# A change to a kernel

A Trainium2 kernel in Tile. Each change is traced through the code before it is run; then its result is given, and at the end why.

## The inputs

From the reference program:

~~~python
D_MODEL = 1024
BATCH = 1
SEQ = 512
DEPTH = 2
BLOCK = 128
HEAD_DIM = 64
N_HEADS_FOX = 16
N_HEADS_DIL = 16
WIDTH_FOX = N_HEADS_FOX * HEAD_DIM
WIDTH_DIL = N_HEADS_DIL * HEAD_DIM
DIL_PATTERNS = ((128, 1), (512, 4), (2048, 16))
N_HEADS_RET = 4
RET_QK_DIM = 256
RET_V_DIM = 512
RET_CHUNK = 128
ROT_BASE = 10000.0
EPS = 1e-6
NEG = -1e30
N_EVEN = (DEPTH + 1) // 2
N_ODD = DEPTH // 2
EVEN_IN = 4 * WIDTH_FOX + N_HEADS_FOX + 4 * WIDTH_DIL
EVEN_MIX = WIDTH_FOX + WIDTH_DIL
ODD_IN = 2 * N_HEADS_RET * RET_QK_DIM + 2 * N_HEADS_RET * RET_V_DIM
ODD_MIX = N_HEADS_RET * RET_V_DIM
kernel_name = "hybrid_fox_dilated_retention_trunk"
f32 = jnp.float32
_drawn_inputs = setup_inputs
def setup_inputs(seed: int = 0) -> dict:
    key = jax.random.key(seed)
    ks = jax.random.split(key, 12)
    x = jax.random.normal(ks[0], (BATCH, SEQ, D_MODEL), f32)
    even_norm = 1.0 + 0.02 * jax.random.normal(ks[1], (N_EVEN, D_MODEL), f32)
    even_w_in = jax.random.normal(ks[2], (N_EVEN, D_MODEL, EVEN_IN), f32) * D_MODEL ** -0.5
    even_b_f = jax.random.uniform(ks[3], (N_EVEN, N_HEADS_FOX), f32, 1.0, 5.0)
    even_w_out = jax.random.normal(ks[4], (N_EVEN, EVEN_MIX, D_MODEL), f32) * EVEN_MIX ** -0.5
    odd_norm = 1.0 + 0.02 * jax.random.normal(ks[5], (N_ODD, D_MODEL), f32)
    odd_w_in = jax.random.normal(ks[6], (N_ODD, D_MODEL, ODD_IN), f32) * D_MODEL ** -0.5
    odd_w_out = jax.random.normal(ks[7], (N_ODD, ODD_MIX, D_MODEL), f32) * ODD_MIX ** -0.5
    final_norm = 1.0 + 0.02 * jax.random.normal(ks[8], (D_MODEL,), f32)
    return {"x": x, "even_norm": even_norm, "even_w_in": even_w_in, "even_b_f": even_b_f,
            "even_w_out": even_w_out, "odd_norm": odd_norm, "odd_w_in": odd_w_in,
            "odd_w_out": odd_w_out, "final_norm": final_norm}
def setup_inputs(seed=0):
    import zlib
    import numpy as np
    out = dict(_drawn_inputs(seed))
    spreads = {}
    factors = {'even_norm': 6.559,
     'final_norm': 8.992,
     'odd_norm': 8.0,
     'odd_w_in': 2.768,
     'odd_w_out': 2.772}
    for name, (base, spread) in spreads.items():
        noise = np.random.default_rng([zlib.crc32(name.encode()), seed]).standard_normal(out[name].shape)
        drawn = base * np.exp(spread * noise) if base else spread * noise
        out[name] = __import__('jax').numpy.asarray(drawn.astype(out[name].dtype))
    for name, factor in factors.items():
        out[name] = (out[name] * factor).astype(out[name].dtype)
    return out
~~~

## The kernel

This version passes the check below. Lines that stand in the diff are not repeated here, as marked.

~~~python
from contextlib import ExitStack
import numpy as np
import concourse.bass as bass
from concourse import mybir
from concourse._compat import with_exitstack
F32 = mybir.dt.float32
F32R = mybir.dt.float32r
AF = mybir.ActivationFunctionType
ALU = mybir.AluOpType
PSUM = bass.MemoryType.PSUM
P = 128
S = 512
D = 1024
KT = D // P
NT = S // P
EPS = 1e-6
MASKED = 1e30
OFF = (0, 128, 384, 768)
OFFT = (0, 512, 896, 1152)
TRI = 1280
def _tables():
    p = np.arange(P)[:, None]
    g = np.arange(S)[None, :]
    ident = np.eye(P, dtype=np.float32)
    d = p - g + 384
    mult = ((d >= 0) & (d <= 128)).astype(np.int64)
    mult += (d >= 0) & (d % 4 == 0)
    mult += (d >= 0) & (d % 16 == 0)
    dil = np.where(mult > 0, -np.log(np.maximum(mult, 1).astype(np.float64)), MASKED).astype(np.float32)
    causal = np.where(np.arange(P)[None, :] <= p, 0.0, MASKED).astype(np.float32)
    half = 128
    inv = (np.float32(1.0) / (np.float32(10000.0) ** np.linspace(0.0, 1.0, half, dtype=np.float32))).astype(np.float32)
    ang = (np.arange(S, dtype=np.float32)[None, :] * inv[:, None]).astype(np.float32)
    rot = np.stack([np.cos(ang.astype(np.float64)), np.sin(ang.astype(np.float64))], axis=1).astype(np.float32)
    lg = np.log1p(-np.power(np.float32(2.0), np.float32(-5.0) - np.arange(4, dtype=np.float32))).astype(np.float32)
    rel = (g - p).astype(np.float64)
    dec = np.where(rel[:, None, :] >= 0,
                   np.exp(lg.astype(np.float64)[None, :, None] * np.maximum(rel, 0.0)[:, None, :]),
                   0.0) / 16.0
    return {"ident": ident, "dil": dil, "causal": causal, "rot": rot, "dec": dec.astype(np.float32)}
@with_exitstack
def trunk(ctx: ExitStack, tc, x, even_norm, even_w_in, even_b_f, even_w_out,
          odd_norm, odd_w_in, odd_w_out, final_norm, ident_d, dil_d, causal_d, rot_d, dec_d, out):
    nc = tc.nc
    pe, act, dve, pool = nc.tensor, nc.scalar, nc.vector, nc.gpsimd
    dma = nc.sync.dma_start
    keep = ctx.enter_context(tc.tile_pool(name="keep", bufs=1))
    wp = ctx.enter_context(tc.tile_pool(name="wp", bufs=3))
    sm = ctx.enter_context(tc.tile_pool(name="sm", bufs=4))
    pp = ctx.enter_context(tc.tile_pool(name="pp", bufs=3, space=PSUM))
    ps_s = ctx.enter_context(tc.tile_pool(name="ps_s", bufs=2, space=PSUM))
    ps_t = ctx.enter_context(tc.tile_pool(name="ps_t", bufs=2, space=PSUM))
    ps_o = ctx.enter_context(tc.tile_pool(name="ps_o", bufs=1, space=PSUM))
    def r32(ap):
        return ap.bitcast(F32)
    xres = keep.tile([P, NT, D], F32, name="xres")
    xT = keep.tile([P, 2, KT, S], F32R, name="xT")
    xsrc = x[0].rearrange("(t p) d -> p t d", p=P)
    for t in range(NT):
# ... lines 60 to 79 stand in the diff
            dve.tensor_tensor(lo, src, r32(hi), ALU.subtract)
# ... lines 81 to 87 stand in the diff
            for k in range(4):
                kt = 4 * q + k
# ... lines 90 to 148 stand in the diff
    with ExitStack() as l0:
        cst = l0.enter_context(tc.tile_pool(name="cst0", bufs=1))
        qp = l0.enter_context(tc.tile_pool(name="qp", bufs=5))
        gp = l0.enter_context(tc.tile_pool(name="gp", bufs=2))
        ap_ = l0.enter_context(tc.tile_pool(name="ap", bufs=4))
        dil = cst.tile([P, S], F32, name="dil")
        dma(out=dil, in_=dil_d)
        causal = cst.tile([P, P], F32, name="causal")
        dma(out=causal, in_=causal_d)
        bf = cst.tile([16, 1], F32, name="bf")
        dma(out=bf, in_=even_b_f.rearrange("o h -> h o"))
        c_th = cst.tile([P, NT, 16], F32, name="c_th")
# ... lines 161 to 167 stand in the diff
            l = cst.tile([P, KT, 16], F32R, name="fwl")
            split(h, l, raw)
# ... lines 170 to 176 stand in the diff
                pe.transpose(zt[:, t, :], z[:, t * P:(t + 1) * P], ident[0:16, 0:16])
            def tl(n):
                return cst.tile([P, NT * 16], F32, tag=n, name=n)
            zz = tl("f_z")
            dve.tensor_copy(zz, zt.rearrange("p t h -> p (t h)"))
            nz = tl("f_nz")
            dve.tensor_scalar(nz, zz, -1.0, None, ALU.mult)
            na = tl("f_na")
            dve.tensor_tensor(na, zz, nz, ALU.min)
            e = tl("f_e")
            act.activation(e, na, AF.Exp)
            den = tl("f_den")
            dve.tensor_scalar(den, e, 2.0, None, ALU.add)
            rec = tl("f_rec")
            dve.reciprocal(rec, den)
            s = tl("f_s")
            dve.tensor_tensor(s, e, rec, ALU.mult)
            s2 = tl("f_s2")
            dve.tensor_tensor(s2, s, s, ALU.mult)
            pol = tl("f_pol")
            dve.tensor_scalar(pol, s2, 1.0 / 21.0, None, ALU.mult)
            for n in (19, 17, 15, 13, 11, 9, 7, 5, 3):
                dve.scalar_tensor_tensor(pol, pol, 1.0 / n, s2, ALU.add, ALU.mult)
            dve.scalar_tensor_tensor(pol, pol, 1.0, s, ALU.add, ALU.mult)
            mz = tl("f_mz")
            dve.tensor_scalar(mz, zz, 0.0, None, ALU.min)
            lf = tl("f_lf")
            dve.scalar_tensor_tensor(lf, pol, -2.0, mz, ALU.mult, ALU.add)
# ... lines 205 to 213 stand in the diff
            for t in range(NT):
# ... lines 215 to 223 stand in the diff
                dma(out=r32(qb[64:128, :, :]), in_=r32(qa[64:128, :, :]))
                dma(out=r32(qb[0:64, 0, :]), in_=r32(qa[64:128, 1, :]))
# ... lines 226 to 333 stand in the diff
        ap1 = l1.enter_context(tc.tile_pool(name="ap1", bufs=2))
        rot = cst.tile([P, 2, S], F32, name="rot")
        dma(out=rot, in_=rot_d)
# ... lines 337 to 411 stand in the diff
    import numpy as _np
    import concourse.bacc as _bacc
    import concourse.tile as _tile
    from concourse import mybir as _mybir
    from concourse.bass_utils import run_bass_kernel_spmd as _run
    nc = _bacc.Bacc("TRN2", target_bir_lowering=False, num_devices=1)
    arrays, args = {}, []
    named = [(name, _np.ascontiguousarray(inputs[name])) for name in _INS] + list(_tables().items())
    for name, a in named:
        arrays[f"in_{name}_dram"] = a
        args.append(nc.dram_tensor(f"in_{name}_dram", a.shape, _mybir.dt.from_np(a.dtype), kind="ExternalInput").ap())
    for i, (shape, dtype) in enumerate(_OUTS):
        dt = _mybir.dt.from_np(_np.dtype(dtype))
        args.append(nc.dram_tensor(f"out_{i}_dram", shape, dt, kind="ExternalOutput").ap())
    with _tile.TileContext(nc) as tc:
        trunk(tc, *args)
    r = _run(nc, [arrays], core_ids=[0])
    got = tuple(r.results[0][f"out_{i}_dram"] for i in range(len(_OUTS)))
    return got[0]
~~~

## The check

Each version is built for the chip and then run in the instruction-level simulator with its race detector on. The run must end, and the outputs must be finite and agree with the reference within bounds. A version can fail by a data race, a semaphore race, a deadlock, NaN or inf, wrong values, a read of memory that it has not written, or a refusal by the build. The simulator fills memory that was never written with NaN and refuses most reads of bytes that still belong to an earlier tile. Tile gives a tile its slot at its first write; tiles of one tag take their slots in the order in which the code first writes them, while other ready work may be reordered; a deadlock over slots is found when the kernel is built.

## Change 1, to the kernel above

~~~diff
--- before.py
+++ after.py
@@ -60,20 +60,26 @@
         dma(out=xres[:, t, :], in_=xsrc[:, t, :])
     ident = keep.tile([P, P], F32, name="ident")
     dma(out=ident, in_=ident_d)
-    eps = keep.tile([P, 1], F32, name="eps")
-    pool.memset(eps, EPS)
     def norm_gain(g_row):
         g = keep.tile([P, D], F32, tag="gain", name="gain")
         dma(out=g, in_=g_row.partition_broadcast(P))
         return g
+    def rstd_of(v):
+        sd = sm.tile([P, 1], F32, tag="sd", name="sd")
+        act.activation(sd, v, AF.Sqrt)
+        r = sm.tile([P, 1], F32, tag="rs", name="rs")
+        dve.reciprocal(r, sd)
+        e = sm.tile([P, 1], F32, tag="re", name="re")
+        dve.scalar_tensor_tensor(e, r, v, r, ALU.mult, ALU.mult)
+        dve.tensor_scalar(e, e, -0.5, 1.5, ALU.mult, ALU.add)
+        dve.tensor_tensor(r, r, e, ALU.mult)
+        return r
     def rms(t, gain, dst):
         ss = sm.tile([P, 1], F32, tag="ss", name="ss")
         act.activation(dst, xres[:, t, :], AF.Square, accum_out=ss)
-        sd = sm.tile([P, 1], F32, tag="sd", name="sd")
-        act.activation(sd, ss, AF.Sqrt, bias=eps, scale=1.0 / D)
-        rs = sm.tile([P, 1], F32, tag="rs", name="rs")
-        dve.reciprocal(rs, sd)
-        dve.scalar_tensor_tensor(dst, xres[:, t, :], rs, gain, ALU.mult, ALU.mult)
+        v = sm.tile([P, 1], F32, tag="var", name="var")
+        dve.tensor_scalar(v, ss, 1.0 / D, EPS, ALU.mult, ALU.add)
+        dve.scalar_tensor_tensor(dst, xres[:, t, :], rstd_of(v), gain, ALU.mult, ALU.mult)
     def split(hi, lo, src, scale=1.0):
         act.activation(hi, src, AF.Copy, scale=scale)
         if scale == 1.0:
@@ -81,7 +87,7 @@
         else:
             dve.scalar_tensor_tensor(lo, src, scale, r32(hi), ALU.mult, ALU.subtract)
     def norm_transpose(t, gain):
-        xn = sm.tile([P, D], F32, tag="xn", name="xn", bufs=2)
+        xn = wp.tile([P, D], F32, tag="raw", name="xn")
         rms(t, gain, xn)
         for q in range(2):
             ps = ps_t.tile([P, 4, P], F32, tag="t", name="ps_xt")
@@ -90,59 +96,125 @@
                 pe.transpose(ps[:, k, :], xn[:, kt * P:(kt + 1) * P], ident)
             dst = xT[:, :, 4 * q:4 * q + 4, t * P:(t + 1) * P]
             split(dst[:, 0], dst[:, 1], ps)
-    def weights(src, deinterleave=False):
-        kt, n = src.shape[0] // P, src.shape[1]
-        raw = wp.tile([P, kt, n], F32, tag="raw", name="w_raw")
-        dma(out=raw, in_=src.rearrange("(k p) c -> p k c", p=P))
-        h = wp.tile([P, kt, n], F32R, tag="wh", name="w_h")
-        l = wp.tile([P, kt, n], F32R, tag="wl", name="w_l")
-        if deinterleave:
-            r = raw.rearrange("p k (f two) -> p k two f", two=2)
-            h4 = h.rearrange("p k (two f) -> p k two f", two=2)
-            l4 = l.rearrange("p k (two f) -> p k two f", two=2)
-            for e in range(2):
-                split(h4[:, :, e], l4[:, :, e], r[:, :, e])
-        else:
-            split(h, l, raw)
-        return h, l
+    plan, loaded, ready = [], [], []
+    def load_next():
+        if plan:
+            src, de = plan.pop(0)
+            raw = wp.tile([P, src.shape[0] // P, src.shape[1]], F32, tag="raw", name="w_raw")
+            dma(out=raw, in_=src.rearrange("(k p) c -> p k c", p=P))
+            loaded.append((raw, de))
+    def split_next():
+        if loaded:
+            raw, de = loaded.pop(0)
+            shape = list(raw.shape)
+            h = wp.tile(shape, F32R, tag="wh", name="w_h")
+            l = wp.tile(shape, F32R, tag="wl", name="w_l")
+            if de:
+                r = raw.rearrange("p k (f two) -> p k two f", two=2)
+                h4 = h.rearrange("p k (two f) -> p k two f", two=2)
+                l4 = l.rearrange("p k (two f) -> p k two f", two=2)
+                for e in range(2):
+                    split(h4[:, :, e], l4[:, :, e], r[:, :, e])
+            else:
+                split(h, l, raw)
+            ready.append((h, l))
+        load_next()
+    def weights():
+        split_next()
+        return ready.pop(0)
+    MM = 0.216
     def three(ps, ah, al, bh, bl, first, last):
         pe.matmul(ps, lhsT=ah, rhs=bh, start=first, stop=False)
         pe.matmul(ps, lhsT=ah, rhs=bl, start=False, stop=False)
         pe.matmul(ps, lhsT=al, rhs=bh, start=False, stop=last)
-    def proj_features(w, c0, deinterleave=False):
-        ps = [pp.tile([P, S], F32, tag="p", name=f"pf{b}") for b in range(2)]
-        for kc in range(2):
-            h, l = weights(w[kc * 512:(kc + 1) * 512, c0:c0 + 256], deinterleave)
-            for b in range(2):
-                for k in range(4):
-                    kt = kc * 4 + k
-                    cs = slice(b * P, (b + 1) * P)
-                    three(ps[b], h[:, k, cs], l[:, k, cs], xT[:, 0, kt, :], xT[:, 1, kt, :],
-                          kt == 0, kt == KT - 1)
-        return ps
-    def proj_tokens(w, c0):
-        ps = [pp.tile([P, 2, 256], F32, tag="p", name=f"pt{b}") for b in range(2)]
-        for kc in range(2):
-            h, l = weights(w[kc * 512:(kc + 1) * 512, c0:c0 + 256])
-            for t in range(NT):
-                for k in range(4):
-                    kt = kc * 4 + k
-                    ts_ = slice(t * P, (t + 1) * P)
-                    three(ps[t // 2][:, t % 2, :], xT[:, 0, kt, ts_], xT[:, 1, kt, ts_], h[:, k, :], l[:, k, :],
-                          kt == 0 and t % 2 == 0, kt == KT - 1 and t % 2 == 1)
-        return ps
-    def out_proj(yh, yl, w, r0, nk):
-        for cq in range(2):
-            ws = [weights(w[r0 + 256 * i:r0 + 256 * (i + 1), cq * 512:(cq + 1) * 512]) for i in range(nk // 2)]
-            for t in range(NT):
-                ps = pp.tile([P, 512], F32, tag="p", name="po")
-                for k in range(nk):
-                    h, l = ws[k // 2]
-                    ts_ = slice(t * P, (t + 1) * P)
-                    three(ps, yh[:, k, ts_], yl[:, k, ts_], h[:, k % 2, :], l[:, k % 2, :], k == 0, k == nk - 1)
-                xr = xres[:, t, cq * 512:(cq + 1) * 512]
-                dve.tensor_tensor(xr, ps, xr, ALU.add)
-    win = even_w_in[0]
+    def proj_features(w, c0, done, deinterleave=False):
+        chunks = [(w[kc * 512:(kc + 1) * 512, c0:c0 + 256], deinterleave) for kc in range(2)]
+        def work():
+            ps = [pp.tile([P, S], F32, tag="p", name=f"pf{b}") for b in range(2)]
+            for kc in range(2):
+                h, l = weights()
+                for b in range(2):
+                    for k in range(4):
+                        kt = kc * 4 + k
+                        cs = slice(b * P, (b + 1) * P)
+                        three(ps[b], h[:, k, cs], l[:, k, cs], xT[:, 0, kt, :], xT[:, 1, kt, :],
+                              kt == 0, kt == KT - 1)
+                        if kt == KT - 1:
+                            done(b, ps[b])
+                        yield 3 * MM
+        return chunks, work(), 48 * MM
+    def proj_tokens(w, c0, done):
+        chunks = [(w[kc * 512:(kc + 1) * 512, c0:c0 + 256], False) for kc in range(2)]
+        def work():
+            ps = [pp.tile([P, 2, 256], F32, tag="p", name=f"pt{b}") for b in range(2)]
+            for kc in range(2):
+                h, l = weights()
+                for t in range(NT):
+                    for k in range(4):
+                        kt = kc * 4 + k
+                        ts_ = slice(t * P, (t + 1) * P)
+                        three(ps[t // 2][:, t % 2, :], xT[:, 0, kt, ts_], xT[:, 1, kt, ts_], h[:, k, :], l[:, k, :],
+                              kt == 0 and t % 2 == 0, kt == KT - 1 and t % 2 == 1)
+                        if kt == KT - 1 and t % 2 == 1:
+                            done(t // 2, ps[t // 2])
+                        yield 1.5 * MM
+        return chunks, work(), 48 * MM
+    def out_proj(y, w, r0, nk, by_tile=None):
+        nc_ = nk // 2
+        chunks = [(w[r0 + 256 * i:r0 + 256 * (i + 1), cq * 512:(cq + 1) * 512], False)
+                  for cq in range(2) for i in range(nc_)]
+        def one(t, cq, ws):
+            yh, yl = y()
+            ps = pp.tile([P, 512], F32, tag="p", name="po")
+            for k in range(nk):
+                h, l = ws[k // 2]
+                ts_ = slice(t * P, (t + 1) * P)
+                three(ps, yh[:, k, ts_], yl[:, k, ts_], h[:, k % 2, :], l[:, k % 2, :], k == 0, k == nk - 1)
+                if k == nk - 1:
+                    xr = xres[:, t, cq * 512:(cq + 1) * 512]
+                    dve.tensor_tensor(xr, ps, xr, ALU.add)
+                yield 3 * MM
+        def work():
+            if by_tile is None:
+                for cq in range(2):
+                    ws = [weights() for _ in range(nc_)]
+                    for t in range(NT):
+                        yield from one(t, cq, ws)
+            else:
+                ws = [[weights() for _ in range(nc_)] for cq in range(2)]
+                for t in range(NT):
+                    for cq in range(2):
+                        yield from one(t, cq, ws[cq])
+                    by_tile(t)
+        return chunks, work(), 24 * nk * MM
+    def interleave(steps, fillers):
+        total = sum(f[2] for f in fillers)
+        spent, n = 0.0, len(steps)
+        flow = (c for f in fillers for c in f[1])
+        for i, step in enumerate(steps):
+            step()
+            while spent < total * (i + 1) / n - 0.3:
+                c = next(flow, None)
+                if c is None:
+                    break
+                spent += c
+        for _ in flow:
+            pass
+    win, win1 = even_w_in[0], odd_w_in[0]
+    late, R = {}, []
+    for hd in range(4):
+        r = dict(hd=hd)
+        qk = [proj_features(win1, c0 + 256 * hd, lambda b, ps, r=r, n=n: late["rotate"](r, n)(b, ps), True)
+              for n, c0 in (("k", 1024), ("q", 0))]
+        v, g = ([proj_tokens(win1, c0 + 512 * hd + 256 * c, lambda b, ps, r=r, n=n, c=c: late[n](r, c)(b, ps))
+                 for c in range(2)] for n, c0 in (("v", 2048), ("g", 4096)))
+        r["proj"] = v + g + qk if hd == 0 else qk + g + v
+        r["out"] = out_proj(lambda r=r: r["y"], odd_w_out[0], 512 * hd, 4,
+                            by_tile=(lambda t: late["final"](t)) if hd == 3 else None)
+        R.append(r)
+    fillers1 = R[0]["proj"] + [f for n in range(4) for f in (([R[n - 1]["out"]] if n else [])
+                                                             + (R[n + 1]["proj"] if n < 3 else []))] + [R[3]["out"]]
+    plan1 = [c for f in fillers1 for c in f[0]]
     gain0 = norm_gain(even_norm[0])
     for t in range(NT):
         norm_transpose(t, gain0)
@@ -161,7 +233,7 @@
         c_dram = l0.enter_context(tc.tile_pool(name="cdram", bufs=1, space=bass.MemoryType.DRAM)).tile(
             [16, S], F32, name="c_dram")
         def forget_gates():
-            c_hs = ap_.tile([16, S], F32, tag="bias", name="c_hs", bufs=1)
+            c_hs = ap_.tile([16, S], F32, tag="bias", name="c_hs", bufs=3)
             raw = cst.tile([P, KT, 16], F32, name="fw")
             dma(out=raw, in_=win[:, 4096:4112].rearrange("(k p) c -> p k c", p=P))
             h = cst.tile([P, KT, 16], F32R, name="fwh")
@@ -170,7 +242,7 @@
             pf = pp.tile([P, S], F32, tag="p", name="pfa")
             for kt in range(KT):
                 three(pf[0:16, :], h[:, kt, :], l[:, kt, :], xT[:, 0, kt, :], xT[:, 1, kt, :], kt == 0, kt == KT - 1)
-            z = ap_.tile([16, S], F32, tag="y", name="fz", bufs=1)
+            z = ap_.tile([16, S], F32, tag="cs", name="fz", bufs=2)
             act.activation(z, pf[0:16, :], AF.Identity, bias=bf, scale=1.0)
             zt = ps_t.tile([P, NT, 16], F32, tag="t", name="ps_zt")
             for t in range(NT):
@@ -205,9 +277,9 @@
             lt = ps_t.tile([16, S], F32, tag="t", name="ps_lt")
             for t in range(NT):
                 pe.transpose(lt[:, t * P:(t + 1) * P], lf[:, t * 16:(t + 1) * 16], ident)
-            lfs = ap_.tile([16, S], F32, tag="tmp", name="lfs", bufs=1)
+            lfs = ap_.tile([16, S], F32, tag="bias", name="lfs", bufs=3)
             dve.tensor_copy(lfs, lt)
-            zero = ap_.tile([16, S], F32, tag="cs", name="zero16", bufs=1)
+            zero = ap_.tile([16, S], F32, tag="cs", name="zero16", bufs=2)
             pool.memset(zero, 0.0)
             dve.tensor_tensor_scan(c_hs, lfs, zero, 0.0, ALU.add, ALU.add)
             ct = ps_t.tile([P, NT, 16], F32, tag="t", name="ps_ct")
@@ -215,9 +287,19 @@
                 pe.transpose(ct[:, t, :], c_hs[:, t * P:(t + 1) * P], ident[0:16, 0:16])
             dve.tensor_scalar(c_th, ct, -1.0, None, ALU.mult)
             dma(out=c_dram, in_=c_hs)
-        def qk_heads(ps, is_q):
-            res = []
-            if is_q:
+        def evac_k(store):
+            def done(b, ps):
+                ka = qp.tile([P, S], F32R, tag="k", name="ka", bufs=6)
+                kb = qp.tile([P, S], F32R, tag="k", name="kb", bufs=6)
+                kl = qp.tile([P, S], F32R, tag="kl", name="kl", bufs=1)
+                split(ka, kl, ps)
+                dma(out=r32(kb[64:128, :]), in_=r32(kl[64:128, :]))
+                dma(out=r32(kb[0:64, :]), in_=r32(ka[64:128, :]))
+                dma(out=r32(ka[64:128, :]), in_=r32(kl[0:64, :]))
+                store.extend([ka, kb])
+            return done
+        def evac_q(store):
+            def done(b, ps):
                 qa = qp.tile([P, 2, S], F32R, tag="q", name="qa")
                 qb = qp.tile([P, 2, S], F32R, tag="q", name="qb")
                 split(qa[:, 0, :], qa[:, 1, :], ps, scale=-0.125)
@@ -226,108 +308,157 @@
                 dma(out=r32(qb[0:64, 1, :]), in_=r32(qa[64:128, 0, :]))
                 dma(out=r32(qa[64:128, 0, :]), in_=r32(qa[0:64, 1, :]))
                 dma(out=r32(qa[64:128, 1, :]), in_=r32(qa[0:64, 0, :]))
-                return qa, qb
-            ka = qp.tile([P, S], F32R, tag="k", name="ka")
-            kb = qp.tile([P, S], F32R, tag="k", name="kb")
-            kl = qp.tile([P, S], F32R, tag="kl", name="kl", bufs=1)
-            split(ka, kl, ps)
-            dma(out=r32(kb[64:128, :]), in_=r32(ka[64:128, :]))
-            dma(out=r32(kb[0:64, :]), in_=r32(kl[64:128, :]))
-            dma(out=r32(ka[64:128, :]), in_=r32(kl[0:64, :]))
-            return ka, kb
-        def group_proj(base):
-            g = {}
-            v = gp.tile([P, NT, 4, P], F32R, tag="v", name="v")
-            for b, ps in enumerate(proj_tokens(win, base["v"])):
+                store.extend([qa, qb])
+            return done
+        def evac_v(store):
+            def done(b, ps):
+                if b == 0:
+                    store.append(gp.tile([P, NT, 4, P], F32R, tag="v", name="v"))
                 src = ps.rearrange("p t (h d) -> p t h d", d=64)
-                vv = v[:, 2 * b:2 * b + 2]
-                for hd in range(4):
-                    hi = slice(0, 64) if hd % 2 == 0 else slice(64, 128)
-                    lo = slice(64, 128) if hd % 2 == 0 else slice(0, 64)
-                    split(vv[:, :, hd, hi], vv[:, :, hd, lo], src[:, :, hd, :])
-            g["v"] = v
-            g["k"] = [t for ps in proj_features(win, base["k"]) for t in qk_heads(ps, False)]
-            g["q"] = [t for ps in proj_features(win, base["q"]) for t in qk_heads(ps, True)]
-            gate = gp.tile([P, 2, S], F32, tag="gate", name="gate")
-            for b, ps in enumerate(proj_features(win, base["g"])):
-                dve.tensor_copy(gate[:, b, :], ps)
-            act.activation(gate, gate, AF.Silu)
-            g["g"] = gate
-            return g
-        def head_attention(q, k, v, hd, bias):
-            st = sm.tile([P, 3, NT], F32, tag="st", name="st")
-            pr = []
-            for i in range(NT):
+                vv = store[0][:, 2 * b:2 * b + 2]
+                split(vv[:, :, 0::2, 0:64], vv[:, :, 0::2, 64:128], src[:, :, 0::2, :])
+                split(vv[:, :, 1::2, 64:128], vv[:, :, 1::2, 0:64], src[:, :, 1::2, :])
+            return done
+        def evac_gate(store):
+            def done(b, ps):
+                if b == 0:
+                    store.append(gp.tile([P, 2, S], F32, tag="gate", name="gate"))
+                dve.tensor_copy(store[0][:, b, :], ps)
+                if b == 1:
+                    act.activation(store[0], store[0], AF.Silu)
+            return done
+        def softmax_block(hs, i):
+            n = P * (i + 1)
+            q, k = hs["q"], hs["k"]
+            ps = ps_s.tile([P, S], F32, tag="s", name="ps_s")
+            qs = slice(i * P, (i + 1) * P)
+            pe.matmul(ps[:, 0:n], lhsT=q[:, 0, qs], rhs=k[:, 0:n], start=True, stop=False)
+            pe.matmul(ps[:, 0:n], lhsT=q[:, 1, qs], rhs=k[:, 0:n], start=False, stop=True)
+            st = sm.tile([P, 3], F32, tag="st", name="st", bufs=8)
+            pi = ap_.tile([P, n], F32, tag=f"p{i}", name="pi", bufs=2)
+            dve.tensor_tensor_reduce(pi[:, 0:n], ps[:, 0:n], hs["bias"](i), 1.0, 3e38, ALU.add, ALU.min,
+                                     st[:, 0:1])
+            act.activation(pi[:, 0:n], pi[:, 0:n], AF.Exp, bias=st[:, 0:1], scale=-1.0, accum_out=st[:, 1:2])
+            dve.reciprocal(st[:, 2:3], st[:, 1:2])
+            pool.tensor_scalar(pi[:, 0:n], pi[:, 0:n], st[:, 2:3], 1.0, ALU.mult, ALU.mult)
+            hs["p"][i] = pi
+        def transpose_block(hs, j):
+            n = S - P * j
+            pt = ps_t.tile([P, S], F32, tag="t", name="ps_pt")
+            for i in range(j, NT):
+                pe.transpose(pt[:, (i - j) * P:(i - j + 1) * P], hs["p"][i][:, j * P:(j + 1) * P], ident)
+            th = ap_.tile([P, S], F32R, tag="pth", name="pth", bufs=3)
+            tl = ap_.tile([P, S], F32R, tag="ptl", name="ptl", bufs=3)
+            split(th[:, 0:n], tl[:, 0:n], pt[:, 0:n])
+            hs["pt"][j] = th, tl
+        def pv_block(hs, j):
+            n = S - P * j
+            if j == 0:
+                hs["o"] = ps_o.tile([P, S], F32, tag="o", name="ps_o")
+            po, v = hs["o"], hs["v"][:, j, hs["hd"], :]
+            th, tl = hs["pt"][j]
+            pe.matmul(po[:, j * P:S], lhsT=v, rhs=th[:, 0:n], start=(j == 0), stop=False)
+            pe.matmul(po[:, j * P:S], lhsT=v, rhs=tl[:, 0:n], start=False, stop=(j == NT - 1))
+        def finish_head(hs):
+            g, (pair, e), po = hs["g"], divmod(hs["hd"], 2), hs["o"]
+            if e == 0:
+                g["y"] = ap_.tile([P, S], F32, tag="y", name="y", bufs=1)
+                g["tmp"] = ap_.tile([P, S], F32, tag="tmp", name="tmp", bufs=1)
+                if pair == 0:
+                    g["yh"] = gp.tile([P, 2, S], F32R, tag="yh", name="yh")
+                    g["yl"] = gp.tile([P, 2, S], F32R, tag="yl", name="yl")
+            y, tmp = g["y"], g["tmp"]
+            stay, move = (slice(0, 64), slice(64, 128)) if e == 0 else (slice(64, 128), slice(0, 64))
+            act.activation(tmp[stay, :], po[move, :], AF.Copy)
+            dve.tensor_tensor(y[stay, :], po[stay, :], tmp[stay, :], ALU.add)
+            if e == 1:
+                pool.tensor_tensor(y, y, g["gate"][0][:, pair, :], ALU.mult)
+                split(g["yh"][:, pair, :], g["yl"][:, pair, :], y)
+        def fox_bias(head):
+            made = {}
+            def make(i):
+                if "cs" not in made:
+                    made["cs"] = ap_.tile([P, S], F32, tag="cs", name="cs", bufs=2)
+                    dma(out=made["cs"], in_=c_dram[head, :].partition_broadcast(P))
                 n = P * (i + 1)
-                ps = ps_s.tile([P, S], F32, tag="s", name="ps_s")
-                qs = slice(i * P, (i + 1) * P)
-                pe.matmul(ps[:, 0:n], lhsT=q[:, 0, qs], rhs=k[:, 0:n], start=True, stop=False)
-                pe.matmul(ps[:, 0:n], lhsT=q[:, 1, qs], rhs=k[:, 0:n], start=False, stop=True)
-                pi = ap_.tile([P, S], F32, tag="p", name="pi")
-                dve.tensor_tensor_reduce(pi[:, 0:n], ps[:, 0:n], bias(i), 1.0, 3e38, ALU.add, ALU.min,
-                                         st[:, 0, i:i + 1])
-                act.activation(pi[:, 0:n], pi[:, 0:n], AF.Exp, bias=st[:, 0, i:i + 1], scale=-1.0,
-                               accum_out=st[:, 1, i:i + 1])
-                dve.reciprocal(st[:, 2, i:i + 1], st[:, 1, i:i + 1])
-                pool.tensor_scalar(pi[:, 0:n], pi[:, 0:n], st[:, 2, i:i + 1], 1.0, ALU.mult, ALU.mult)
-                pr.append(pi)
-            po = ps_o.tile([P, S], F32, tag="o", name="ps_o")
-            for j in range(NT):
-                n = S - P * j
-                pt = ps_t.tile([P, S], F32, tag="t", name="ps_pt")
-                for i in range(j, NT):
-                    pe.transpose(pt[:, (i - j) * P:(i - j + 1) * P], pr[i][:, j * P:(j + 1) * P], ident)
-                th = ap_.tile([P, S], F32R, tag="pth", name="pth", bufs=3)
-                tl = ap_.tile([P, S], F32R, tag="ptl", name="ptl", bufs=3)
-                split(th[:, 0:n], tl[:, 0:n], pt[:, 0:n])
-                pe.matmul(po[:, j * P:S], lhsT=v[:, j, hd, :], rhs=th[:, 0:n], start=(j == 0), stop=False)
-                pe.matmul(po[:, j * P:S], lhsT=v[:, j, hd, :], rhs=tl[:, 0:n], start=False, stop=(j == NT - 1))
-            return po
-        def group_attention(g, bias_of):
-            yh = gp.tile([P, 2, S], F32R, tag="yh", name="yh")
-            yl = gp.tile([P, 2, S], F32R, tag="yl", name="yl")
-            for pair in range(2):
-                y = ap_.tile([P, S], F32, tag="y", name="y", bufs=1)
-                tmp = ap_.tile([P, S], F32, tag="tmp", name="tmp", bufs=1)
-                for e in range(2):
-                    hd = 2 * pair + e
-                    po = head_attention(g["q"][hd], g["k"][hd], g["v"], hd, bias_of(hd))
-                    keep_, move = (slice(0, 64), slice(64, 128)) if e == 0 else (slice(64, 128), slice(0, 64))
-                    act.activation(tmp[keep_, :], po[move, :], AF.Copy)
-                    dve.tensor_tensor(y[keep_, :], po[keep_, :], tmp[keep_, :], ALU.add)
-                pool.tensor_tensor(y, y, g["g"][:, pair, :], ALU.mult)
-                split(yh[:, pair, :], yl[:, pair, :], y)
-            return yh, yl
-        def fox_bias(head):
-            cs = ap_.tile([P, S], F32, tag="cs", name="cs", bufs=1)
-            dma(out=cs, in_=c_dram[head, :].partition_broadcast(P))
-            bias = ap_.tile([P, TRI], F32, tag="bias", name="bias", bufs=1)
-            for i in range(NT):
-                n = P * (i + 1)
-                ct = c_th[:, i, head:head + 1]
-                row = bias[:, OFF[i]:OFF[i] + n]
-                pool.tensor_scalar(row, cs[:, 0:n], 1.0, ct, ALU.mult, ALU.add)
+                row = ap_.tile([P, S], F32, tag="bias", name="bias", bufs=3)
+                pool.tensor_scalar(row[:, 0:n], made["cs"][:, 0:n], 1.0, c_th[:, i, head:head + 1],
+                                   ALU.mult, ALU.add)
                 pool.tensor_tensor(row[:, n - P:n], row[:, n - P:n], causal, ALU.add)
-            return lambda i: bias[:, OFF[i]:OFF[i] + P * (i + 1)]
+                made[i] = row[:, 0:n]
+            return make, made.__getitem__
         def dil_bias(head):
-            return lambda i: dil[:, 384 - P * i:S]
-        groups = []
-        for j in range(4):
-            groups.append((dict(q=4112 + 256 * j, k=5136 + 256 * j, v=6160 + 256 * j, g=7184 + 256 * j),
-                           dil_bias, 0, 1024 + 256 * j))
-        for j in range(4):
-            groups.append((dict(q=256 * j, k=1024 + 256 * j, v=2048 + 256 * j, g=3072 + 256 * j),
-                           fox_bias, 4 * j, 256 * j))
-        for n, (base, bias, h0, r0) in enumerate(groups):
-            if n == 3:
-                forget_gates()
-            g = group_proj(base)
-            yh, yl = group_attention(g, lambda hd: bias(h0 + hd))
-            out_proj(yh, yl, even_w_out[0], r0, 2)
-    win1 = odd_w_in[0]
-    gain1 = norm_gain(odd_norm[0])
-    for t in range(NT):
-        norm_transpose(t, gain1)
+            return (lambda i: None), (lambda i: dil[:, 384 - P * i:S])
+        G = []
+        for base, bias, h0, r0 in (
+                [((4112 + 256 * j, 5136 + 256 * j, 6160 + 256 * j, 7184 + 256 * j), dil_bias, 0, 1024 + 256 * j)
+                 for j in range(4)] +
+                [((256 * j, 1024 + 256 * j, 2048 + 256 * j, 3072 + 256 * j), fox_bias, 4 * j, 256 * j)
+                 for j in range(4)]):
+            g = dict(q=[], k=[], v=[], gate=[], r0=r0, heads=[])
+            cq, ck, cv, cg = base
+            g["proj"] = [proj_tokens(win, cv, evac_v(g["v"])), proj_features(win, cg, evac_gate(g["gate"])),
+                         proj_features(win, ck, evac_k(g["k"])), proj_features(win, cq, evac_q(g["q"]))]
+            g["out"] = out_proj(lambda g=g: (g["yh"], g["yl"]), even_w_out[0], r0, 2)
+            for hd in range(4):
+                make, get = bias(h0 + hd)
+                g["heads"].append(dict(g=g, hd=hd, make=make, bias=get, p={}, pt={}))
+            G.append(g)
+        heads = [h for g in G for h in g["heads"]]
+        def gates():
+            forget_gates()
+            yield 6.0
+        def last_tile(t):
+            if t == 0:
+                late["gain1"] = norm_gain(odd_norm[0])
+            norm_transpose(t, late["gain1"])
+        G[7]["out"] = out_proj(lambda: (G[7]["yh"], G[7]["yl"]), even_w_out[0], G[7]["r0"], 2, by_tile=last_tile)
+        order = []
+        for n in range(8):
+            f = []
+            if n == 2:
+                f.append(([], gates(), 6.0))
+            nxt = G[n + 1]["proj"] if n < 7 else []
+            f += nxt[:1]
+            if n:
+                f.append(G[n - 1]["out"])
+            f += nxt[1:]
+            order.append(f)
+        for f in G[0]["proj"] + [f for fs in order for f in fs] + [G[7]["out"]]:
+            plan.extend(f[0])
+        plan.extend(plan1)
+        def step(hn, k):
+            def go():
+                ahead = 4 * hn + k + 2
+                if ahead < 4 * len(heads) and hn < len(heads):
+                    heads[ahead // 4]["make"](3 - ahead % 4)
+                if hn < len(heads):
+                    hs = heads[hn]
+                    hs["q"], hs["k"] = hs["g"]["q"][hs["hd"]], hs["g"]["k"][hs["hd"]]
+                    hs["v"] = hs["g"]["v"][0]
+                    softmax_block(hs, 3 - k)
+                if 0 <= hn - 1 < len(heads):
+                    transpose_block(heads[hn - 1], k)
+                if k == 0:
+                    if 0 <= hn - 2:
+                        pv_block(heads[hn - 2], 3)
+                        finish_head(heads[hn - 2])
+                elif 0 <= hn - 1 < len(heads):
+                    pv_block(heads[hn - 1], k - 1)
+            return go
+        load_next()
+        load_next()
+        split_next()
+        for f in G[0]["proj"]:
+            for _ in f[1]:
+                pass
+        for n in range(8):
+            steps = [step(hn, k) for hn in range(4 * n, 4 * n + 4) for k in range(4)]
+            if n == 7:
+                steps += [step(32, k) for k in range(4)] + [step(33, 0)]
+            interleave(steps, order[n])
+        for _ in G[7]["out"][1]:
+            pass
     with ExitStack() as l1:
         cst = l1.enter_context(tc.tile_pool(name="cst1", bufs=1))
         hp = l1.enter_context(tc.tile_pool(name="hp", bufs=1))
@@ -337,75 +468,101 @@
         cos, sin = rot[:, 0, :], rot[:, 1, :]
         dec = cst.tile([P, 4, S], F32, name="dec")
         dma(out=dec, in_=dec_d)
-        def rotated(c0, tag):
-            x1, x2 = proj_features(win1, c0, deinterleave=True)
-            hi = hp.tile([P, 2, S], F32R, tag=tag + "h", name=tag + "h", bufs=1)
-            lo = hp.tile([P, 2, S], F32R, tag=tag + "l", name=tag + "l", bufs=1)
-            t = [ap1.tile([P, S], F32, tag=f"rt{i}", name=f"rt{i}", bufs=1) for i in range(4)]
-            dve.tensor_tensor(t[0], x1, cos, ALU.mult)
-            dve.tensor_tensor(t[2], x1, sin, ALU.mult)
-            dve.tensor_tensor(t[1], x2, sin, ALU.mult)
-            dve.tensor_tensor(t[3], x2, cos, ALU.mult)
-            pool.tensor_tensor(t[0], t[0], t[1], ALU.subtract)
-            pool.tensor_tensor(t[2], t[2], t[3], ALU.add)
-            split(hi[:, 0, :], lo[:, 0, :], t[0])
-            split(hi[:, 1, :], lo[:, 1, :], t[2])
-            return hi, lo
-        for hd in range(4):
-            vh = hp.tile([P, NT, S], F32R, tag="vh", name="vh")
-            vl = hp.tile([P, NT, S], F32R, tag="vl", name="vl")
-            for c in range(2):
+        def rotate_done(r, which):
+            def done(b, ps):
+                if b == 0:
+                    r["t"] = [ap1.tile([P, S], F32, tag=f"rt{i}", name=f"rt{i}", bufs=1) for i in range(4)]
+                    dve.tensor_tensor(r["t"][0], ps, cos, ALU.mult)
+                    dve.tensor_tensor(r["t"][2], ps, sin, ALU.mult)
+                    return
+                t = r["t"]
+                hi = hp.tile([P, 2, S], F32R, tag=which + "h", name=which + "h")
+                lo = hp.tile([P, 2, S], F32R, tag=which + "l", name=which + "l")
+                dve.tensor_tensor(t[1], ps, sin, ALU.mult)
+                dve.tensor_tensor(t[3], ps, cos, ALU.mult)
+                pool.tensor_tensor(t[0], t[0], t[1], ALU.subtract)
+                pool.tensor_tensor(t[2], t[2], t[3], ALU.add)
+                split(hi[:, 0, :], lo[:, 0, :], t[0])
+                split(hi[:, 1, :], lo[:, 1, :], t[2])
+                r[which] = hi, lo
+            return done
+        def v_done(r, c):
+            def done(b, ps):
+                if b == 0 and c == 0:
+                    r["v"] = (hp.tile([P, NT, S], F32R, tag="vh", name="vh"),
+                              hp.tile([P, NT, S], F32R, tag="vl", name="vl"))
                 cs = slice(256 * c, 256 * (c + 1))
-                for b, ps in enumerate(proj_tokens(win1, 2048 + 512 * hd + 256 * c)):
-                    split(vh[:, 2 * b:2 * b + 2, cs], vl[:, 2 * b:2 * b + 2, cs], ps)
-            gate = hp.tile([P, NT, S], F32, tag="gate1", name="gate1", bufs=2)
-            for c in range(2):
+                split(r["v"][0][:, 2 * b:2 * b + 2, cs], r["v"][1][:, 2 * b:2 * b + 2, cs], ps)
+            return done
+        def g_done(r, c):
+            def done(b, ps):
+                if b == 0 and c == 0:
+                    r["g"] = hp.tile([P, NT, S], F32, tag="gate1", name="gate1", bufs=2)
                 cs = slice(256 * c, 256 * (c + 1))
-                for b, ps in enumerate(proj_tokens(win1, 4096 + 512 * hd + 256 * c)):
-                    dve.tensor_copy(gate[:, 2 * b:2 * b + 2, cs], ps)
-            act.activation(gate, gate, AF.Silu)
-            kh, kl = rotated(1024 + 256 * hd, "k")
-            qh, ql = rotated(256 * hd, "q")
-            ah = hp.tile([P, TRI], F32R, tag="ah", name="ah")
-            al = hp.tile([P, TRI], F32R, tag="al", name="al")
-            for j in range(NT):
-                n = S - P * j
-                ps = ps_s.tile([P, S], F32, tag="s", name="ps_a")
-                for e in range(2):
-                    three(ps[:, 0:n], kh[:, e, j * P:(j + 1) * P], kl[:, e, j * P:(j + 1) * P],
-                          qh[:, e, j * P:S], ql[:, e, j * P:S], e == 0, e == 1)
-                a = ap1.tile([P, S], F32, tag="a", name="a")
-                dve.tensor_tensor(a[:, 0:n], ps[:, 0:n], dec[:, hd, 0:n], ALU.mult)
-                split(ah[:, OFFT[j]:OFFT[j] + n], al[:, OFFT[j]:OFFT[j] + n], a[:, 0:n])
-            yh = hp.tile([P, 4, S], F32R, tag="y1h", name="y1h")
-            yl = hp.tile([P, 4, S], F32R, tag="y1l", name="y1l")
-            for i in range(NT):
-                po = ps_o.tile([P, S], F32, tag="o", name="ps_r")
-                for j in range(i + 1):
-                    c = OFFT[j] + (i - j) * P
-                    three(po, ah[:, c:c + P], al[:, c:c + P], vh[:, j, :], vl[:, j, :], j == 0, j == i)
-                stt = sm.tile([P, 6], F32, tag="bn", name="bn")
-                dve.bn_stats(stt, po)
-                mv = sm.tile([P, 2], F32, tag="mv", name="mv")
-                dve.bn_aggr(mv, stt)
-                sd = sm.tile([P, 1], F32, tag="sd", name="sd1")
-                act.activation(sd, mv[:, 1:2], AF.Sqrt, bias=eps, scale=1.0)
-                rs = sm.tile([P, 1], F32, tag="rs", name="rs1")
-                dve.reciprocal(rs, sd)
-                yn = ap1.tile([P, S], F32, tag="yn", name="yn")
-                dve.tensor_scalar(yn, po, mv[:, 0:1], rs, ALU.subtract, ALU.mult)
-                pool.tensor_tensor(yn, yn, gate[:, i, :], ALU.mult)
-                pt = ps_t.tile([P, 4, P], F32, tag="t", name="ps_yt")
-                for k in range(4):
-                    pe.transpose(pt[:, k, :], yn[:, k * P:(k + 1) * P], ident)
-                split(yh[:, :, i * P:(i + 1) * P], yl[:, :, i * P:(i + 1) * P], pt)
-            out_proj(yh, yl, odd_w_out[0], 512 * hd, 4)
-    gainf = norm_gain(final_norm)
-    dst = out[0].rearrange("(t p) d -> p t d", p=P)
-    for t in range(NT):
-        o = sm.tile([P, D], F32, tag="xn", name="o", bufs=2)
-        rms(t, gainf, o)
-        dma(out=dst[:, t, :], in_=o)
+                dve.tensor_copy(r["g"][:, 2 * b:2 * b + 2, cs], ps)
+                if b == 1 and c == 1:
+                    act.activation(r["g"], r["g"], AF.Silu)
+            return done
+        def scores(r, j):
+            n = S - P * j
+            (kh, kl), (qh, ql) = r["k"], r["q"]
+            if j == 0:
+                r["a"] = (hp.tile([P, TRI], F32R, tag="ah", name="ah"), hp.tile([P, TRI], F32R, tag="al", name="al"))
+            ps = ps_s.tile([P, S], F32, tag="s", name="ps_a")
+            for e in range(2):
+                three(ps[:, 0:n], kh[:, e, j * P:(j + 1) * P], kl[:, e, j * P:(j + 1) * P],
+                      qh[:, e, j * P:S], ql[:, e, j * P:S], e == 0, e == 1)
+            a = ap1.tile([P, S], F32, tag="a", name="a")
+            dve.tensor_tensor(a[:, 0:n], ps[:, 0:n], dec[:, r["hd"], 0:n], ALU.mult)
+            split(r["a"][0][:, OFFT[j]:OFFT[j] + n], r["a"][1][:, OFFT[j]:OFFT[j] + n], a[:, 0:n])
+        def retain(r, i):
+            (ah, al), (vh, vl) = r["a"], r["v"]
+            po = ps_o.tile([P, S], F32, tag="o", name="ps_r")
+            for j in range(i + 1):
+                c = OFFT[j] + (i - j) * P
+                three(po, ah[:, c:c + P], al[:, c:c + P], vh[:, j, :], vl[:, j, :], j == 0, j == i)
+            stt = sm.tile([P, 6], F32, tag="bn", name="bn")
+            dve.bn_stats(stt, po)
+            mv = sm.tile([P, 2], F32, tag="mv", name="mv")
+            dve.bn_aggr(mv, stt)
+            v = sm.tile([P, 1], F32, tag="var", name="var1")
+            dve.tensor_scalar(v, mv[:, 1:2], EPS, None, ALU.add)
+            yn = ap1.tile([P, S], F32, tag="yn", name="yn")
+            dve.tensor_scalar(yn, po, mv[:, 0:1], rstd_of(v), ALU.subtract, ALU.mult)
+            pool.tensor_tensor(yn, yn, r["g"][:, i, :], ALU.mult)
+            r["yn", i] = yn
+        def y_block(r, i):
+            if i == 0:
+                r["y"] = (hp.tile([P, 4, S], F32R, tag="y1h", name="y1h"), hp.tile([P, 4, S], F32R, tag="y1l", name="y1l"))
+            pt = ps_t.tile([P, 4, P], F32, tag="t", name="ps_yt")
+            for k in range(4):
+                pe.transpose(pt[:, k, :], r["yn", i][:, k * P:(k + 1) * P], ident)
+            split(r["y"][0][:, :, i * P:(i + 1) * P], r["y"][1][:, :, i * P:(i + 1) * P], pt)
+        def steps_of(r):
+            f = [(scores, 0), (scores, 1), (retain, 0), (scores, 2), (retain, 1), (y_block, 0), (scores, 3),
+                 (retain, 2), (y_block, 1), (retain, 3), (y_block, 2), (y_block, 3)]
+            return [lambda fn=fn, i=i: fn(r, i) for fn, i in f]
+        late.update(rotate=rotate_done, v=v_done, g=g_done)
+        for f in R[0]["proj"]:
+            for _ in f[1]:
+                pass
+        for n in range(4):
+            fill = []
+            if n:
+                fill.append(R[n - 1]["out"])
+            if n < 3:
+                fill += R[n + 1]["proj"]
+            interleave(steps_of(R[n]), fill)
+        dst = out[0].rearrange("(t p) d -> p t d", p=P)
+        def final(t):
+            if t == 0:
+                late["gain"] = norm_gain(final_norm)
+            o = wp.tile([P, D], F32, tag="raw", name="o")
+            rms(t, late["gain"], o)
+            dma(out=dst[:, t, :], in_=o)
+        late["final"] = final
+        for _ in R[3]["out"][1]:
+            pass
 _INS = ['x', 'even_norm', 'even_w_in', 'even_b_f', 'even_w_out', 'odd_norm', 'odd_w_in', 'odd_w_out', 'final_norm']
 _OUTS = [((1, 512, 1024), 'float32')]
 def kernel(**inputs):
~~~

### Trace

1. The hunks, in order.
- `eps` goes. `rstd_of` arrives (tags `sd`, `rs`, `re`), and `rms` adds tag `var`.
- `xn` moves from pool `sm` to `wp`, tag `raw`.
- `weights` becomes `plan`/`loaded`/`ready` with `load_next` and `split_next` (tags `raw`, `wh`, `wl`, three slots each by `bufs=3`).
- `proj_features`, `proj_tokens` and `out_proj` become generators. `out_proj` gains `by_tile`, and `interleave` mixes steps with fillers.
- `forget_gates` moves tiles from tags `y` and `tmp` to `cs` (2) and `bias` (3).
- `evac_k` writes `kb` in another row order, `k` gets 6 slots, and `evac_v` uses strided heads.
- Attention splits into `softmax_block`, `transpose_block`, `pv_block` and `finish_head`, run one head apart.
- Layer 1 splits into `scores`, `retain` and `y_block`, with late evacuation callbacks. The final norm runs per tile, with `o` in tag `raw`.

2. `rstd_of`: r = 1/sqrt(v), e = r·v·r, then r·(1.5 − 0.5e). This is one Newton step. `v` is a `[P, 1]` per-partition scalar, and each name is written before it is read. It closes.

3. Does the new `kb` still match `qb`? The code gives kb = [kh; kl]. The lines kept give qb plane 0 = [ql; qh] and plane 1 = [qh; ql]. Plane 0 yields ql·kh + qh·kl and plane 1 yields qh·kh + ql·kl. All four terms appear once, so the sum is unchanged. In `evac_v`, even heads keep hi at 0:64 and odd heads at 64:128, as in the old loop. The operands are partition plus three dims. This closes.

4. Space in layer 0, in bytes per partition.
- `keep`: 16384 + 32768 + 512 + 4096 = 53760.
- `wp`: 9 × 4096 = 36864.
- `sm`, padded to 32: about 1152.
- `cst0`: 2048 + 512 + 32 + 256 + 1536 + 11 × 256 = 7200.
- `qp`: 20480 + 12288 + 2048 = 34816.
- `gp`: 16384 + 8192 + 16384 = 40960.
- `ap`: 10240 + 12288 + 4096 + 4096 + 6144 = 36864.

The sum is 211616. The Trainium skill's SBUF page gives about 208 KiB usable, so it fits by about 1,200 bytes. PSUM is 3 + 2 + 2 + 1 = 8 banks.

5. Does the plan order match consumption? `plan` gets G[0] proj, `order[0..7]`, G[7] out, then `plan1`. `plan1` is R[0] proj; R[1] proj; R[0] out, R[2] proj; R[1] out, R[3] proj; R[2] out; R[3] out. The `interleave` calls ask in that order. The prologue leaves one split pair in `ready` and two raws in `loaded`, and each `weights()` keeps that depth. `xn` in `last_tile` then has the third `raw` slot. It closes.

6. Is `yh` written before `out_proj` reads it? `finish_head(heads[hn - 2])` runs at k = 0, so head 4n−1 (pair 1, e = 1) finishes at hn = 4n+1, which is step index 4 of round n. For n = 1 the total is 240 × 0.216 = 51.84. After step index 3 the filler limit is 51.84 × 4/16 − 0.3 = 12.66. The v projection costs 10.368, so G[0]'s `out_proj` starts at index 3. Its spending goes 11.016 (t=0, k=0), 11.664 (t=0, k=1), 12.312, 12.96.

Thus t=0 and t=1 both issue k=1 matmuls on `yh[:, 1, :]` before `split(g["yh"][:, pair, :], ...)` for pair 1 has been traced. The tile exists, since pair 0 made it, but plane 1 is unwritten at that point. Tile orders by traced accesses, so the read precedes the write. In round 7 the limit at index 1 is 10.368 × 2/21 − 0.3 = 0.687, above 0.648, so the same early k=1 read happens again. This is a fault met when the program runs.

7. Weight slots `wh`/`wl`, three each, by consumer.
- A projection holds one pair plus one ready.
- Layer 0 `out_proj` with nc_ = 1 does the same. G[7] with `by_tile` takes `ws` of two, plus one ready: 3, which fits.
- Layer 1 `out_proj` with nk = 4 has nc_ = 2. Without `by_tile` that is two held plus one ready: 3, which fits.
- R[3] has `by_tile` set (`if hd == 3`), so `ws = [[weights() for _ in range(nc_)] for cq in range(2)]` takes four pairs a, b, c, d, and all four are read for every t from 0 to 3.

8. Can d get a slot? Its first write needs one of a, b, c released. Pair a is last read at t=3, cq=0, and c at t=3, cq=1. In code order, t=0, cq=1 needs d at k=2 and 3 (`ws[k // 2]`), well before t=3.

9. Could reordering free a by running all cq=0 matmuls first? Their outputs share tag `p` (3 slots), first written in code order: (0,0), (0,1), (1,0), (1,1), (2,0), (2,1), (3,0).
- (0,0) finishes on a and b and is evacuated.
- (0,1) opens on c at k=0, takes a slot and stops for d.
- (1,0) passes through another slot. (1,1) opens and stops.
- (2,0) uses the last slot and frees it. (2,1) takes it and stops.
- (3,0) has no slot. It is the last reader of a and b.

So a waits for (3,0), (3,0) waits for a `p` slot, those slots wait for d, and d waits for a, b or c. Pair c is also read by the blocked (3,1). The cycle closes even with the freest ordering. No printed line raises `wp` above `bufs=3`, nor does `wh` or `wl` carry its own `bufs`.

10. Remaining places.
- Layer 0 `v`, two slots: G[2]'s first write in round 1 is traced at index 2, while G[0]'s last `pv_block` is at index 4. Those matmuls do not depend on the new v, and one `p` slot stays free, so other ready work gets past.
- `q` (5 slots): new tiles come at index 15, after all softmax steps of the group. `k` (6 slots): the first pair comes at index 11, with four live.
- Layer 1 `kh` (1 slot) is rewritten after R[0]'s `scores` of blocks 2 and 3, which use `ps_s` and do not need the new k. R[1]'s v callbacks begin after `retain(3)`.
- Layer 1 space is about 196224 bytes, so it fits.

11. Two faults stand. The early read of `yh[:, 1, :]` would show once the simulator runs. The four live `wh`/`wl` pairs against three slots in R[3]'s `by_tile` output projection form a cycle on every schedule, and slot deadlocks are found at build, before any run. The deadlock is therefore forecast first; the unwritten read ranks second.

Verdict before the run: it deadlocks (chance of passing: 3 in 100).

### Result

The version deadlocked.

~~~text
DeadlockException: Deadlock detected!
Tile w_h_10196 (needed by I-10198, InstActivation from kernel.py::84) is waiting for a slot of tag 'wh' of pool 'wp' (bufs=3); all of that tag's slots are held by w_h_10046, w_h_10186, w_h_10192.
Tile po_10331 (needed by I-10332, InstMatmult from kernel.py::127) is waiting for a slot of tag 'p' of pool 'pp' (bufs=3); all of that tag's slots are held by po_10214, po_10259, po_10302.
If the tiles on a line above must be live at the same time, raise bufs= for their tag or give some of them another tag.
  line 583, in kernel: with _tile.TileContext(nc) as tc:
~~~

## Trying a fix

Steps 7 to 9 found it: `w_h_10196` is the fourth pair, `w_h_10046`, `w_h_10186` and `w_h_10192` hold `wh`; `po_10331` waits behind `po_10214`, `po_10259` and `po_10302`. Layer 0 lacks space for fourth slots in `wp`, so here the tile order is changed instead. Step 6's early read is mended too.

~~~diff
--- before.py
+++ after.py
@@ -176,9 +176,11 @@
                 yield 3 * MM
         def work():
-            if by_tile is None:
+            if by_tile is None or nc_ > 1:
                 for cq in range(2):
                     ws = [weights() for _ in range(nc_)]
                     for t in range(NT):
                         yield from one(t, cq, ws)
+                        if by_tile is not None and cq == 1:
+                            by_tile(t)
             else:
                 ws = [[weights() for _ in range(nc_)] for cq in range(2)]
@@ -457,5 +459,7 @@
             if n == 7:
                 steps += [step(32, k) for k in range(4)] + [step(33, 0)]
-            interleave(steps, order[n])
+            for go in steps[:4]:
+                go()
+            interleave(steps[4:], order[n])
         for _ in G[7]["out"][1]:
             pass
~~~

`R[3]` now holds two pairs plus one ready; the fourth waits only for column half 0, and `final(t)` follows both halves. Fillers start after step index 4, where `finish_head` writes plane 1 of `yh`, in round 7 too. No tile is added, so layer 0 stays at 211616 bytes. New layer 0 tiles are written no earlier than before. The remaining risk is a fault in values or addresses that the build failure hid. Chance of passing: 80 in 100.

The patched version passed the check.

The run confirms that the reordered loop, with the fillers held back, builds and passes; the patched version was not run on a chip. It cures the slot cycle. In `R[3]` no `final(t)` can start during column half 0, and no filler interleaves with the first four steps of a layer 0 round, although rounds 0 and 2 needed no delay. Neither hunk was run alone.

## Why change 1 failed

The rule comes from the message: tiles that must be live at the same time need as many slots as there are tiles, or another tag. What protected these lines before the change was the old loop, which asked for `ws` inside `for cq in range(2)`, two pairs at a time, and placed every reader of column half 0, in code order, before column half 1 asked for its pairs.

On a chip. The build stops while the instructions are being ordered, so no program exists and nothing reaches a chip.

The trace in hindsight. Steps 7 to 9 decided it, and both lines of the message match them.

Step 10 is false as a general count. "new tiles come at index 15": in round 0 the first q tiles come at index 14 (38.232 < 38.58), before that group's last softmax step. "the first pair comes at index 11": in round 0 it is 10, in round 2 it is 12. The slot conclusions survive, and the message lists no `q`, `k` or `v` tag.

Step 6 recounts correctly, but no run met its early read: the first build stopped before any run, and the patched version no longer contains the read. Its pass is no separate proof of that fault.

To carry over. When a loop is turned from column-outer to tile-outer, count the weight tiles that stay live across the whole loop against their tag's `bufs`, for each caller's `nk`, then check whether accumulators opened early can block the last reader.
